# A change to a kernel

A Trainium2 kernel in raw Bass. Each change is traced through the code before it is run; then its result is given, and at the end why.

## The inputs

From the reference program:

~~~python
D_MODEL = 2048
BATCH = 1
SEQ = 256
DEPTH = 1
CTX_LEN = 256
GRID_W = 64
CHUNK = 128
EPS = 1e-6
ADA_CHUNKS = 6
R_HEADS = 8
R_DK = 64
R_DV = 128
R_QK = R_HEADS * R_DK
R_WIDTH = R_HEADS * R_DV
ROPE_BASE = 10000.0
M_HEADS = 4
M_DK = 128
M_DV = 256
M_QK = M_HEADS * M_DK
M_WIDTH = M_HEADS * M_DV
M_CONV = 3
M_N_GATES = 2 * 2 * M_HEADS
P_HEADS = 8
P_NKEYS = 128
P_EXPERTS = P_NKEYS * P_NKEYS
P_DQ = 256
P_TOPK = 16
P_BLOCK = 128
IN_SPLITS = (R_QK, R_QK, R_WIDTH, R_WIDTH, M_QK, M_QK, M_WIDTH, M_WIDTH, M_N_GATES, D_MODEL, D_MODEL)
IN_COLS = 2 * R_QK + 2 * R_WIDTH + 2 * M_QK + 2 * M_WIDTH + M_N_GATES + 2 * D_MODEL
N_MEM = 256
NEG = -1e30
POOL_WINDOWS = (2, 4, 8, 16)
POOL_GROUPS = 4
POOL_GW = D_MODEL // 8
POOL_W = POOL_GROUPS * POOL_GW
SWA_CONFIGS = ((128, 1), (512, 4), (2048, 16))
SWA_GROUPS = 3
SWA_HPG = 4
SWA_HEADS = SWA_GROUPS * SWA_HPG
HEAD_DIM = 128
SWA_QKV = SWA_HEADS * HEAD_DIM
SWA_OUT = SWA_HPG * HEAD_DIM
BLK = 128
GLA_HEADS = 4
def setup_inputs(seed=0):
    out = dict(first_inputs(seed))
    for name, value in second_inputs(seed + 1).items():
        if name != "x":
            out[name + "_2"] = value
    return out
def setup_inputs(seed=0):
    import zlib
    import numpy as np
    out = dict(_drawn_inputs(seed))
    spreads = {}
    factors = {}
    for name, (base, spread) in spreads.items():
        noise = np.random.default_rng([zlib.crc32(name.encode()), seed]).standard_normal(out[name].shape)
        drawn = base * np.exp(spread * noise) if base else spread * noise
        out[name] = jnp.asarray(drawn.astype(out[name].dtype))
    for name, factor in factors.items():
        out[name] = (out[name] * factor).astype(out[name].dtype)
    return out
~~~

## The kernel

This version passes the check below. Parts that the changes do not touch are left out, as marked.

~~~python
from contextlib import ExitStack
import numpy as np
import concourse.bass as bass
from concourse import mybir
F32 = mybir.dt.float32
F32R = mybir.dt.float32r
U32 = mybir.dt.uint32
ALU = mybir.AluOpType
ACT = mybir.ActivationFunctionType
AX = mybir.AxisListType.X
ds = bass.ds
P = 128
T = 256
TB = T // P
D = 2048
KB = D // P
CG = 512
EPS = 1e-6
SLOTS = 4
TILE_K = 4
R_HEADS, R_DK, R_DV = 8, 64, 128
# ... lines 22 to 28 left out
PEER_H, PEER_K, PEER_TOP = 8, 128, 16
HP = 2 * PEER_H
PICKS = PEER_H * PEER_TOP
# ... lines 32 to 44 left out
class Steps:
    def __init__(self, eng, sem):
        self.eng, self.sem, self.n, self.moved = eng, sem, 0, 0
    def __call__(self, ins):
        ins.then_inc(self.sem, 1)
        self.n += 1
        self.eng.wait_ge(self.sem, self.n + self.moved)
    def enter(self, i, per):
        self.first, self.per, self.moved = self.n, per, i * per
# ... lines 54 to 58 left out
    def sem(name):
        e.phase_sems.append(nc.alloc_semaphore(name=name))
        return e.phase_sems[-1]
# ... lines 62 to 146 left out
def phase_opening(nc, e):
    ring, ps, io = e.ring, e.ps, e.io
    with ExitStack() as ctx:
        sem = phase_semaphores(nc, e)
        sb = lambda name, shape, dt=F32: ctx.enter_context(nc.sbuf_tensor(name, shape, dt))
# ... lines 152 to 273 left out
        def _(act):
# ... lines 275 to 280 left out
            act.dma_start(e.ident[:], io["k_ident"]).then_inc(rows_in, 16)
# ... lines 282 to 291 left out
            for f in range(PAIRS):
                act.wait_ge(x_turned, f + 1)
                act.activation(e.hT[:, 2 * f:2 * f + 2].rearrange("p k t -> p (k t)"), ps[:, 4 + f % 2], ACT.Copy).then_inc(x_out, 1)
            act.wait_ge(ctx_turned_out, PAIRS)
            def modulate_x(k):
                if k not in summed_by_vector:
                    act.activation(x_sum(k), blocks(e.hT[:, k]), ACT.Identity, scale=e.scale1[:, k, 0:1], bias=e.ada[:, k, 0:1])
                else:
                    act.wait_ge(x_summed, summed_by_vector.index(k) + 1)
                act.activation(e.hT_hi[:, k], e.hT[:, k], ACT.Identity, scale=e.scale1[:, k, 0:1], bias=e.ada[:, k, 0:1]).then_inc(h_out, 1)
            def modulate_ctx(k):
                scale, shift = e.scale1[:, k, 1:2], e.ada[:, k, 1:2]
                act.activation(e.ch_sum[k], e.chT[:, k], ACT.Identity, scale=scale, bias=shift)
                act.activation(e.chT_hi[:, k], e.chT[:, k], ACT.Identity, scale=scale, bias=shift).then_inc(ctx_out, 1)
# ... lines 306 to 311 left out
            def columns(c):
                first, at_context = CHUNKS[c]
                if c == N - 1:
                    act.wait_ge(cond_done, ADA2 // SUM_GROUPS)
                    act.wait_ge(gates_kept, 1)
                if c == CONTEXT:
                    act.wait_ge(gates_done, 1)
                for j in range(width[c]):
                    if j < width[c] - 1:
                        act.wait_ge(tb_done, sum(width[:c]) - c + j + 1)
                    else:
                        act.wait_ge(split.free, split.free_after((c + 1) * SLOTS))
                    cols, at = (e.lat[:, j], first) if j < TB else (e.cxt[:, j - TB], at_context)
                    dst, src = cols[:, at:at + CG], out_bank(first_out[c] + j)
                    if first in (MV, MV + CG):
                        at += (first - MV) // M_DV
                        dst = cols[:, at:at + 2 * V_STRIDE].rearrange("p (h e) -> p h e", e=V_STRIDE)[:, :, 0:M_DV]
                        src = src.rearrange("p (h e) -> p h e", e=M_DV)
                    act.activation(dst, src, ACT.Copy).then_inc(cols_out, 1)
# ... lines 331 to 335 left out
                split.write_hi(act, ring, (m, base), m)
                modulate(m * TILE_K)
# ... lines 338 to 347 stand in the diff
            columns(N - 1)
        @block.gpsimd
# ... lines 350 to 364 left out
        def _(pe):
# ... lines 366 to 370 left out
            def dense_piece(m, h, j):
# ... lines 372 to 381 left out
                for kk in range(split.HALF):
                    k = t * TILE_K + h * split.HALF + kk
                    (hi, lo), w_hi, w_lo = lhs(k, j), split.hi[:, at, kk], split.lo[:, at, kk]
                    pe.matmul(out_bank(q), hi, w_hi, start=(k == 0), stop=False, skip_group_check=True)
                    pe.matmul(out_bank(q), hi, w_lo, start=False, stop=False, skip_group_check=True)
                    mm = pe.matmul(out_bank(q), lo, w_hi, start=False, stop=(k == KB - 1), skip_group_check=True)
# ... lines 388 to 402 left out
            def turn_x(f):
                for first, bank, kept, turned in ((0, 4, x_out, x_turned), (TB, 2, ctx_turned_out, ctx_turned)):
                    if f >= 2:
                        pe.wait_ge(kept, f - 1)
                    for kk in range(2):
                        for tb in range(TB):
                            tr = pe.transpose(ps[:, bank + f % 2, (kk * TB + tb) * P:(kk * TB + tb + 1) * P],
                                              normed[first + tb][:, (2 * f + kk) * P:(2 * f + kk + 1) * P], e.ident[:])
                    tr.then_inc(turned, 1)
            def turn_stage(s):
                pe.wait_ge(stage_out, s + 1)
                for i in range(TILE_K):
                    tr = pe.transpose(ps[:, 6 + s % 2, i * P:(i + 1) * P], stage_rows[:, s % 2, i * P:(i + 1) * P], e.ident[:])
                tr.then_inc(stage_turned, 1)
            def gate_columns():
                pe.wait_ge(gate_lo_ready, 1)
                for j, (hi, lo) in enumerate(((lambda k: e.hT_hi[:, k], lambda k: e.hT_lo[:, :, k]), (lambda k: e.chT_hi[:, k], lambda k: e.chT_lo[k]))):
                    for k in range(KB):
                        pe.matmul(ps[0:2 * N_GATES, 1, j * T:(j + 1) * T], w_gate_split[:, k].rearrange("p a n -> p (a n)"), hi(k),
                                  start=(k == 0), stop=(k == KB - 1), skip_group_check=True)
                        mm = pe.matmul(ps[0:N_GATES, 1, j * T:(j + 1) * T], w_gate_hi[:, k], lo(k), start=False, stop=(k == KB - 1), skip_group_check=True)
# ... lines 424 to 435 left out
            pe.transpose(ps[:, 6, 0:92], rows_b[:], e.ident[0:92, 0:92]).then_inc(rows_turned, 1)
            pe.transpose(ps[:, 7, 0:P], rows_a[:], e.ident[:]).then_inc(rows_turned, 1)
# ... lines 438 to 586 left out
class WeightSplit:
# ... lines 588 to 595 left out
    def write_hi(self, act, ring, piece, m, halves=(0, 1)):
        slot, turn = piece
        ring.arrived(act, slot, turn)
        for h in halves:
            act.wait_ge(self.free, m * 2 + (h + 1))
            act.activation(self.hi[:, self.place(slot, h)], ring.tile[:, slot, h * self.HALF:(h + 1) * self.HALF], ACT.Copy).then_inc(self.hi_ready, 1)
# ... lines 602 to 649 left out
def phase_first_block(nc, e):
    ring, ps, io, lat, cxt = e.ring, e.ps, e.io, e.lat, e.cxt
    with ExitStack() as ctx:
        sem = phase_semaphores(nc, e)
        sb = lambda name, shape, dt=F32: ctx.enter_context(nc.sbuf_tensor(name, shape, dt))
# ... lines 655 to 661 left out
        N_COLS, N_OUT = len(COLS), D // CG
# ... lines 663 to 670 left out
        GROUPS = N_COLS + 3 * N_OUT
# ... lines 672 to 734 left out
        LF_AT, SUM_AT = HEAD_AT[2], HEAD_AT[-1] + 1
        R_NORM = SUM_AT + 2
# ... lines 737 to 807 left out
        def _(pe):
# ... lines 809 to 928 left out
            def numerator(n):
# ... lines 930 to 935 left out
                for tb in range(TB):
                    blocks = [j for j in range(J) if j >= TB or j == tb or (j > tb) == (d == 1)]
                    for i, j in enumerate(blocks):
                        begin, end = i == 0, i == len(blocks) - 1
                        weight = ew[:, n % 2, j, tb * P:(tb + 1) * P]
# ... lines 941 to 952 left out
            def turn_merged(f):
# ... lines 954 to 956 left out
                for a in range(2):
                    for tb in range(TB):
                        tr = pe.transpose(ps[:, fill_bank(f), a * T + tb * P:a * T + (tb + 1) * P],
                                          gate_r(f // 2)[:, tb, (f % 2 * 2 + a) * P:(f % 2 * 2 + a + 1) * P], e.ident[:])
# ... lines 961 to 995 left out
        def _(act):
            def columns(g):
                act.wait_ge(split.free, split.free_after(M0 + tiles_at_end[g]))
                if g == 0:
                    act.wait_ge(kdec_ready, 2)
                if g == 1:
                    act.wait_ge(state_done, 1)
                for i in range(2):
                    if g == 7 + i:
                        act.wait_ge(normed, 2)
                if g == N_COLS - 1:
                    act.wait_ge(y_ready, 1)
                for tb in range(TB):
                    act.activation(cols_at[g][:, tb], ps[:, 2 * (g % 2) + tb], cols_fn[g]).then_inc(cols_out, 1)
# ... lines 1010 to 1015 left out
            def below_max(n):
# ... lines 1017 to 1021 left out
                for j in range(J):
                    x = act.activation(ew[:, n % 2, j], max_rows[:, r], ACT.Exp, scale=-1.0, bias=us[:, j, r:r + 1])
                x.then_inc(exp_ready, 1)
            def copy_hi(f, turned_sem, at, out_sem):
                act.wait_ge(turned_sem, f + 1)
                for a in range(2):
                    x = act.activation(at(2 * f + a), ps[:, fill_bank(f), a * T:(a + 1) * T].rearrange("p (b t) -> p b t", b=TB), ACT.Copy)
# ... lines 1029 to 1035 left out
            for m in range(SLOTS_ALL):
                if m + 1 < SLOTS_ALL:
                    split.write_hi(act, ring, ((m + 1) % SLOTS, base + (m + 1) // SLOTS), M0 + m + 1)
# ... lines 1039 to 1049 stand in the diff
                    if m == TURN_AT[f]:
                        act.wait_ge(turn_done, f + 1)
                        act.activation(turned[:, f].rearrange("p a t -> p (a t)"), ps[:, turn_bank[f]], ACT.Copy,
                                       scale=R_DK ** -0.5 if f in (2, 3) else 1.0).then_inc(turn_out, 1)
                if m == STATE_AT + 1:
                    act.wait_ge(state_done, 1)
                    act.activation(state, ps[:, V:V + 2].rearrange("p b (h e) -> p (b h) e", e=R_DV), ACT.Copy).then_inc(state_out, 1)
                for h in range(R_HEADS):
                    if m == OUT_AT[h]:
                        act.wait_ge(y_done, h + 1)
                        act.activation(ret_y[:, :, h * R_DV:(h + 1) * R_DV], ps[:, V + h % 2, 0:T].rearrange("p (b e) -> p b e", b=TB),
                                       ACT.Copy).then_inc(y_out, 1)
                for h in range(R_HEADS):
                    if m == HEAD_AT[h] - 1:
                        act.wait_ge(dlog_ready, h + 1)
# ... lines 1065 to 1073 stand in the diff
                        act.wait_ge(conv_ready, i + 1)
                        act.activation(convs[i][3], convs[i][3], ACT.Silu).then_inc(silu_out, 1)
                if m == SUM_AT + 2:
# ... lines 1077 to 1101 left out
            act.activation(ps[:, 6, 0:1], e.ident[:, 0:1], ACT.Sqrt)
        @block.vector
        def _(dve):
# ... lines 1105 to 1135 left out
            def weigh_ret(h):
                dve.wait_ge(dexp_ready, h + 1)
                for s in range(TB):
                    on = dti[:, h % 2, s, s * P:(s + 1) * P]
                    x = dve.tensor_tensor(on, on, e.ident[:], ALU.add)
# ... lines 1141 to 1375 left out
def phase_peer(nc, e):
    ring, ps, io, TOP = e.ring, e.ps, e.io, PEER_TOP
    with ExitStack() as ctx:
        sem = phase_semaphores(nc, e)
        sb = lambda name, shape, dt=F32: ctx.enter_context(nc.sbuf_tensor(name, shape, dt))
        base, N, NB = ring.turn, HP * PEER_K // CG, CG // P
        GROUPS, ROWS = TB * PICKS // 2, 4
        next_turn = base + N + 2 * MEM_W // CG
        PER_TB, PER_ROUTE = GROUPS // TB, TOP // 2
        ROUTES, R_PICKS = GROUPS // PER_ROUTE, TOP
# ... lines 1386 to 1389 left out
        PARTS, SPREAD_FROM = 4, 6
# ... lines 1391 to 1395 left out
        query_ends = lambda G: [u for u, part in query_parts(G) if part == PARTS - 1] if G >= 0 else []
        def lists_at(r):
            return 8 * r - 6 if r < PEER_H else 8 * PEER_H - 6 + 6 * (r - PEER_H)
        down, up = nc.alloc_sbuf_tensor_at("down_rows", [P, ROWS, D], F32, offset=e.split2_at), sb("up_rows", [P, ROWS, D])
        scores, acc = sb("key_scores", [P, HP, TB, PEER_K]), sb("expert_sum", [P, D])
# ... lines 1401 to 1414 left out
        expert, weight = sb("picked_experts", [P, TB * PICKS], U32), sb("picked_weights", [P, TB * PICKS])
        dots, share = (sb(f"pick_{n}", [P, TB * PICKS]) for n in ("dots", "share"))
        gelu = dots
# ... lines 1418 to 1427 left out
        THIRD_CHUNK, third_query = EARLY_CHUNK + 1, acc[:].rearrange("p (a n) -> p a n", a=TILE_K)
        gt2_row, GATE_ROW = spare_tile[0:1].rearrange("p a n -> p (a n)"), PER_TB - 8
        query_tile = lambda n, s: early_query[s] if n == EARLY_CHUNK else third_query if n == THIRD_CHUNK and s == 0 else ring.tile[:, s]
        diag_even, diag_odd = (lambda G: diag[:, 2 + G % 2]), (lambda G: diag[:, G % 2])
# ... lines 1432 to 1437 left out
        g_pre, xn = mem[0], (h2[:, 0], up[:, 0])
# ... lines 1439 to 1443 left out
        square_out = ps[:, 0:4].rearrange("p b n -> p (b n)")
        x1_ready, x1_squared = sem("x1_ready"), sem("x1_squared")
# ... lines 1446 to 1452 stand in the diff
        lists_read, shifted, exp_done = sem("lists_read"), sem("softmax_shifted"), sem("softmax_exp")
        picks_ready, weights_ready, go = sem("picks_ready"), sem("weights_ready"), sem("gather_go")
        down_landed = [sem(f"down_landed{s}") for s in range(ROWS)]
        up_landed = [sem(f"up_landed{s}") for s in range(ROWS)]
        dot_done, share_ready, diag_ready = sem("dot_done"), sem("share_ready"), sem("diag_ready")
        even_added, odd_added, sum_taken = sem("even_added"), sem("odd_added"), sem("sum_taken")
        gt2_first_in = sem("gt2_first_in")
        rows_spread, rows_out, x2_ready, x2_squared, xf_ready, xf_squared = sem("tail_rows_spread"), sem("tail_rows_out"), sem("x2_ready"), sem("x2_squared"), sem("xf_ready"), sem("xf_squared")
        x2_var, x2_root, bank_summed = sem("x2_var_ready"), sem("x2_root_ready"), sem("bank_summed")
        rows_in, xn_ready, xn_turned, hi_out, lo_out = sem("tail_rows_in"), sem("pre_xn_ready"), sem("pre_xn_turned"), sem("pre_hi_out"), sem("pre_lo_out")
        mem_in, mem_squares, mem_var, mem_root = sem("mem_in"), sem("mem_squares"), sem("mem_var"), sem("mem_root")
# ... lines 1464 to 1469 left out
        TAIL = PER_TB
# ... lines 1471 to 1478 left out
        XN = XF + 7
        ROW_AT = (XF - 2, XF + 3, XF + 5)
# ... lines 1481 to 1487 stand in the diff
            query_source = lambda n, s: k_tile(io["peer_query"][0], s, slice(n * CG, (n + 1) * CG))
            for s in (3, 1, 0, 2):
                if s == 1:
                    sp.wait_ge(e.split.free, e.split.free_after(e.split_tiles))
                if s == 0:
                    sp.dma_start(third_query, query_source(THIRD_CHUNK, 0)).then_inc(third_query_in, 16)
# ... lines 1494 to 1503 left out
            sp.wait_ge(dot_done, PICKS)
# ... lines 1505 to 1510 left out
            sp.wait_ge(dot_done, TB * PICKS)
# ... lines 1512 to 1527 left out
        def _(pool):
            for G in range(GROUPS):
# ... lines 1530 to 1535 left out
                for p in (2 * G, 2 * G + 1):
                    if p >= ROWS:
                        pool.wait_ge(dot_done, p - ROWS + 1)
                        pool.sem_inc(go, 1)
                    pool.indirect_dma_start(down[:, p % ROWS], None, io["peer_down"][0],
                                            bass.IndirectOffsetOnAxis(ap=expert[:, p:p + 1], axis=0)).then_inc(down_landed[p % ROWS], 16)
                if G == 0:
                    pool.wait_ge(turned, KEYS_TURNED)
                for p in (2 * G, 2 * G + 1):
                    if G >= 2:
                        pool.wait_ge(odd_added if p % 2 else even_added, G - 1)
                        pool.sem_inc(go, 1)
                    pool.indirect_dma_start(up[:, p % ROWS], None, io["peer_up"][0],
                                            bass.IndirectOffsetOnAxis(ap=expert[:, p:p + 1], axis=0)).then_inc(up_landed[p % ROWS], 16)
            for f in range(FILLS_X - 1):
                pool.wait_ge(x2_ready, 1 + f + 1)
                pool.tensor_tensor(part(e.x[:, 1], f), part(acc[:], f), part(final_g, f), ALU.mult).then_inc(xf_ready, 1)
# ... lines 1553 to 1556 left out
        def _(pe):
            def query(u, parts):
# ... lines 1559 to 1561 left out
                for s in parts:
# ... lines 1563 to 1567 left out
                    elif nb == 0 and n == THIRD_CHUNK and s == 0:
                        pe.wait_ge(third_query_in, 16)
# ... lines 1570 to 1592 left out
            def turn_keys(n, f):
                if n >= 2:
                    pe.wait_ge(turned_out, n - 1)
                for a in range(4):
                    tr = pe.transpose(ps[:, 4 + n % 2, a * P:(a + 1) * P], keys(4 * f + a), e.ident[:])
                tr.then_inc(turned, 1)
            def turn_h2(n, tb, g):
# ... lines 1600 to 1602 left out
                for a in range(4):
                    tr = pe.transpose(ps[:, 4 + n % 2, a * P:(a + 1) * P], h2[:, tb, (4 * g + a) * P:(4 * g + a + 1) * P], e.ident[:])
                tr.then_inc(turned, 1)
            def turn_xn(tb, f):
# ... lines 1607 to 1610 left out
                for a in range(4):
                    tr = pe.transpose(ps[:, fill_bank(tb, f), a * P:(a + 1) * P], xn[tb][:, (4 * f + a) * P:(4 * f + a + 1) * P], e.ident[:])
                tr.then_inc(xn_turned, 1)
            def early_products(t):
                ring.arrived(pe, t, next_turn)
                for kk in range(TILE_K):
                    k = t * TILE_K + kk
                    mm = pe.matmul(ps[:, 0], e.hT[:, k, P:2 * P], ring.tile[:, t, kk], start=(k == 0), stop=False, skip_group_check=True)
                if t == EARLY - 1:
                    mm.then_inc(early_done, 1)
            def first_tile(t):
                split = e.split2
                pe.wait_ge(lo_out, FILLS_X + t + 1)
                for h in range(2):
# ... lines 1625 to 1629 left out
                    for kk in range(split.HALF):
                        k = t * TILE_K + h * split.HALF + kk
                        (hi, lo), w_hi, w_lo = e.h_split(k, 1), split.hi[:, at, kk], split.lo[:, at, kk]
                        pe.matmul(ps[:, 1], hi, w_hi, start=(k == 0), stop=False, skip_group_check=True)
                        pe.matmul(ps[:, 1], hi, w_lo, start=False, stop=False, skip_group_check=True)
                        mm = pe.matmul(ps[:, 1], lo, w_hi, start=False, stop=False, skip_group_check=True)
                    mm.then_inc(split.free, 1)
            def last_product(t, h, kk):
# ... lines 1638 to 1640 left out
                pe.matmul(e.last_bank(1), hi, w_hi, start=False, stop=False, skip_group_check=True)
                pe.matmul(e.last_bank(1), hi, w_lo, start=False, stop=False, skip_group_check=True)
                mm = pe.matmul(e.last_bank(1), lo, w_hi, start=False, stop=(k == KB - 1), skip_group_check=True)
# ... lines 1644 to 1667 left out
            for u in range(2, 4):
                score(u)
# ... lines 1670 to 1690 stand in the diff
                    mm.then_inc(odd_added, 1)
                for u in query_ends(G - 1):
# ... lines 1693 to 1695 left out
                if 0 <= G - MEM_TURN < KB // 2:
# ... lines 1697 to 1700 left out
                    for a in range(2):
                        for tb in range(TB):
                            tr = pe.transpose(ps[:, f % 2, (a * TB + tb) * P:(a * TB + tb + 1) * P], mem[tb][:, (2 * f + a) * P:(2 * f + a + 1) * P], e.ident[:])
                    tr.then_inc(mem_turned, 1)
                if 0 <= G - KV < KV_PIECES:
# ... lines 1706 to 1711 left out
                    for kk in range(KV_K):
                        k = t * KV_K + kk
                        for n in range(N_KV):
                            mm = pe.matmul(ps[:, 2 * n + tb], memT[:, k, tb * P:(tb + 1) * P], kv_tile(s)[:, kk, n], start=(k == 0), stop=(k == KB - 1),
                                           skip_group_check=True)
# ... lines 1717 to 1720 left out
                if G == GATE_ROW:
# ... lines 1722 to 1724 left out
                    for b in range(FILLS_X):
                        mm = pe.matmul(ps[:, b], e.ident[0:1, 0:1].to_broadcast([1, P]), part(gt2_row, b), start=True, stop=True)
                    mm.then_inc(gt2_row_spread, 1)
                for i in range(3):
                    if G == ROW_AT[i]:
# ... lines 1730 to 1734 left out
                        for b in range(FILLS_X):
                            mm = pe.matmul(ps[:, b], e.ident[32 * i:32 * i + 1, 32 * i:32 * i + 1].to_broadcast([1, P]), part(row(i), b), start=True, stop=True)
# ... lines 1737 to 1751 left out
        def _(act):
            step = e.act_step
            def copy_query(u):
# ... lines 1755 to 1762 left out
                act.activation(qT[:, u % 2, cols], ps[:, u % 2, cols], ACT.Copy).then_inc(q_out, 1)
            def copy_score(u):
                i, tbs = UNITS[u]
                act.wait_ge(s_done, u + 1)
                cols = slice(tbs[0] * P, (tbs[-1] + 1) * P)
                act.activation(scores[:, i].rearrange("p b k -> p (b k)")[:, cols], ps[:, 2 + u % 2, cols], ACT.Copy).then_inc(s_out, 1)
            def copy_keys(n, f):
                act.wait_ge(turned, n + 1)
                act.activation(keysT[:, 4 * f:4 * f + 4].rearrange("p a k -> p (a k)"), ps[:, 4 + n % 2], ACT.Copy).then_inc(turned_out, 1)
            def copy_h2(n, tb, g):
                act.wait_ge(turned, n + 1)
                act.activation(e.hT[:, 4 * g:4 * g + 4, tb * P:(tb + 1) * P], ps[:, 4 + n % 2].rearrange("p (a t) -> p a t", a=4),
                               ACT.Copy).then_inc(turned_out, 1)
            def softmax_exp(r):
                w = weight[:, r * R_PICKS:(r + 1) * R_PICKS]
                act.wait_ge(shifted, r + 1)
                act.activation(w, w, ACT.Exp).then_inc(exp_done, 1)
            def copy_hi(tb, f):
# ... lines 1781 to 1783 left out
                if tb == 0 and f < EARLY:
                    act.activation(e.hT[:, 4 * f:4 * f + 4, P:2 * P], turned_xn, ACT.Copy).then_inc(full_out, 1)
                act.activation(e.hT_hi[:, 4 * f:4 * f + 4, tb * P:(tb + 1) * P], turned_xn, ACT.Copy).then_inc(hi_out, 1)
# ... lines 1787 to 1805 left out
            for u in range(2, 4):
                copy_score(u)
# ... lines 1808 to 1837 stand in the diff
                        softmax_exp(r)
                if G == GATE_ROW + 1:
                    act.wait_ge(gt2_row_spread, 1)
                    act.activation(gt2_first, square_out, ACT.Copy).then_inc(gt2_first_in, 1)
# ... lines 1842 to 1844 left out
                for i in range(3):
                    if G == ROW_AT[i] + 1:
# ... lines 1847 to 1849 left out
                        act.activation(spread[i], square_out, ACT.Copy).then_inc(rows_out, 1)
# ... lines 1851 to 1869 left out
                if 0 <= G - MEM_SCALE < TB:
                    j = G - MEM_SCALE
                    act.wait_ge(mem_inverse, 1)
                    act.activation(mem[j], mem[j], ACT.Copy, scale=mem_rstd[:, j:j + 1]).then_inc(mem_normed, 1)
                if 0 <= G - (MEM_TURN + 1) < KB // 2:
                    f = G - (MEM_TURN + 1)
                    act.wait_ge(mem_turned, f + 1)
                    act.activation(memT[:, 2 * f], ps[:, f % 2, 0:T], ACT.Copy, scale=e.cols_b[:, 72 + 2 * f:73 + 2 * f])
                    act.activation(memT[:, 2 * f + 1], ps[:, f % 2, T:2 * T], ACT.Copy, scale=e.cols_b[:, 73 + 2 * f:74 + 2 * f]).then_inc(mem_turned_out, 1)
                if G == KV + KV_PIECES + 1:
                    act.wait_ge(kv_tb_done, 1)
                    act.wait_ge(ring.used, used_after((N + N_KV) * SLOTS, base))
                    for n in range(N_KV):
                        for tb in range(TB):
                            act.activation(e.kv[:, tb, n * CG:(n + 1) * CG], ps[:, 2 * n + tb], ACT.Copy).then_inc(kv_out, 1)
                if 0 <= G - (XN + 2) < FILLS_X:
                    copy_hi(0, G - (XN + 2))
            act.activation(unused[:], e.ident[:, 0:1], ACT.Sqrt)
            act.wait_ge(dot_done, TB * PICKS)
            e.split2.write_hi(act, ring, next_tile(0), 0, halves=(0,))
            for f in range(FILLS_X):
                act.wait_ge(x2_ready, 1 + f + 1)
                act.activation(part(up[:, 1], f), part(acc[:], f), ACT.Square, accum_out=parts[:, 0, f:f + 1]).then_inc(x2_squared, 1)
                if f:
                    act.wait_ge(xf_ready, 1 + f)
                    act.activation(part(up[:, 0], f - 1), part(e.x[:, 1], f - 1), ACT.Square, accum_out=parts[:, 1, f - 1:f]).then_inc(xf_squared, 1)
            act.wait_ge(xf_ready, 1 + FILLS_X)
            act.activation(part(up[:, 0], FILLS_X - 1), part(e.x[:, 1], FILLS_X - 1), ACT.Square, accum_out=parts[:, 1, FILLS_X - 1:]).then_inc(xf_squared, 1)
# ... lines 1898 to 1905 left out
        def _(dve):
# ... lines 1907 to 1914 left out
            def pair_list(r):
# ... lines 1916 to 1918 left out
                dve.tensor_tensor(weight[:, r * R_PICKS:(r + 1) * R_PICKS], best[:], best[:, 0:1].to_broadcast([P, TOP]), ALU.subtract).then_inc(shifted, 1)
# ... lines 1920 to 1957 left out
            def normalize(r):
                w = weight[:, r * R_PICKS:(r + 1) * R_PICKS]
# ... lines 1960 to 1962 left out
                dve.tensor_scalar(w, w, total[:], None, ALU.mult).then_inc(weights_ready, 1)
            def add_even(G):
# ... lines 1965 to 1976 stand in the diff
            def variance_xf(tb):
                step(dve.scalar_tensor_tensor(var[:, 1, tb:tb + 1], sums[:, 1, tb:tb + 1], 1.0 / D, inverse[:, tb:tb + 1], ALU.mult, ALU.mult))
# ... lines 1979 to 2014 left out
            for G in range(GROUPS):
                for p in (2 * G, 2 * G + 1):
                    dve.wait_ge(down_landed[p % ROWS], in_turn(p))
                    dve.tensor_tensor_reduce(down[:, p % ROWS], down[:, p % ROWS], h2[:, G // PER_TB], 1.0, 0.0, ALU.mult, ALU.add,
                                             dots[:, p:p + 1]).then_inc(dot_done, 1)
                for r in range(1, ROUTES):
# ... lines 2021 to 2025 left out
                    if at == 4:
                        normalize(r)
                    if at in (0, 1):
                        key_list(r, at)
                if G == TAIL:
                    dve.wait_ge(even_added, PER_TB)
                    dve.wait_ge(odd_added, PER_TB)
                    dve.wait_ge(gt2_first_in, 1)
                    dve.tensor_tensor(gt2_first, up_sum, gt2_first, ALU.mult).then_inc(sum_taken, 1)
# ... lines 2035 to 2041 stand in the diff
                    dve.wait_ge(rows_out, 1)
                    dve.tensor_tensor(xf_first, e.x[:, 0], final_g, ALU.mult).then_inc(xf_ready, 1)
# ... lines 2044 to 2054 left out
                if G == MEM_SCALE - 3:
                    dve.wait_ge(mem_squares, TB)
                    dve.tensor_scalar(mem_rstd[:], mem_ss[:], 1.0 / D, EPS, ALU.mult, ALU.add).then_inc(mem_var, 1)
                if G == MEM_SCALE - 1:
                    dve.wait_ge(mem_root, 1)
                    dve.reciprocal(mem_rstd[:], mem_rstd[:]).then_inc(mem_inverse, 1)
            dve.wait_ge(even_added, GROUPS - 1)
            dve.wait_ge(rows_out, 2)
            step(dve.tensor_tensor(acc[:], acc[:], gt2, ALU.mult))
            step(dve.tensor_tensor(e.x[:, 1], e.x[:, 1], acc[:], ALU.add))
            for f in range(FILLS_X):
                dve.wait_ge(bank_summed, f + 1)
                step(dve.tensor_tensor(ps[:, 4 + f], ps[:, 4 + f], part(gt2, f), ALU.mult))
                dve.tensor_tensor(part(acc[:], f), ps[:, 4 + f], part(e.x[:, 1], f), ALU.add).then_inc(x2_ready, 1)
            dve.wait_ge(x2_ready, 1 + FILLS_X)
            dve.wait_ge(xf_ready, 1 + FILLS_X - 1)
            dve.tensor_tensor(part(e.x[:, 1], FILLS_X - 1), part(acc[:], FILLS_X - 1), part(final_g, FILLS_X - 1), ALU.mult).then_inc(xf_ready, 1)
# ... lines 2072 to 2091 left out
def phase_second_projection(nc, e):
    ring, ps, io, p2 = e.ring, e.ps, e.io, e.p2
    with ExitStack() as ctx:
        sem = phase_semaphores(nc, e)
        sb = lambda name, shape, dt=F32: ctx.enter_context(nc.sbuf_tensor(name, shape, dt))
# ... lines 2097 to 2142 left out
        G, W = len(POOL_WINDOWS), 2 * P
# ... lines 2144 to 2355 left out
        def _(act):
            X, Y, U = 4, 5, 7
            def copy_out(n):
                act.wait_ge(o_done, n + 1)
                act.activation(p2[:, :, q_at(n):q_at(n) + P], ps[:, head_bank(n), 0:T].rearrange("p (b c) -> p b c", b=TB), ACT.Copy).then_inc(o_out, 1)
            def copy_qk(n):
# ... lines 2362 to 2367 left out
                act.activation(qk(n)[:, T:2 * T], ps[:, head_bank(n), T:2 * T], ACT.Copy).then_inc(qk_out, 1)
# ... lines 2369 to 2373 left out
            def copy_ex(n):
# ... lines 2375 to 2377 left out
                if n < NSWA:
                    act.activation(exT(n)[:, 0], ps[:, head_bank(n), 0:T], ACT.Copy)
                    act.activation(exT(n)[:, 1, P:T], ps[:, head_bank(n), T + P:2 * T], ACT.Copy).then_inc(ex_out, 1)
                else:
                    act.activation(exT(n).rearrange("p s t -> p (s t)"), ps[:, head_bank(n)], ACT.Copy).then_inc(ex_out, 1)
# ... lines 2383 to 2390 left out
            for m in range(SLOTS_ALL):
                if m + 1 > EARLY:
                    split.write_hi(act, ring, ((m + 1) % SLOTS, base + (m + 1) // SLOTS), m + 1)
                if m == 2 * SLOTS + 1:
                    act.wait_ge(lr_in, 16)
                    act.activation(w_lr_hi, w_lr, ACT.Copy).then_inc(lr_hi_ready, 1)
# ... lines 2397 to 2414 left out
                for h in range(H):
# ... lines 2416 to 2421 left out
                    if m == Z_AT[h] + 2:
                        act.wait_ge(rest_ready, h + 1)
                        act.activation(shrink(h), u, ACT.Exp, scale=1.0 / TAU).then_inc(exps, 1)
                        act.activation(grow(h), u, ACT.Exp, scale=-1.0 / TAU).then_inc(exps, 1)
                        act.activation(rest(h), rest(h), ACT.Exp, scale=1.0 / TAU).then_inc(exps, 1)
                    if m == GLA_AT[h] + 1:
                        act.wait_ge(kd_turned, h + 1)
                        act.activation(kd_tok(h), ps[:, U, 0:T].rearrange("p (b n) -> p b n", b=TB), ACT.Copy).then_inc(kd_out, 1)
# ... lines 2430 to 2441 left out
                for g in range(G):
                    if m == POOL_AT[g]:
# ... lines 2444 to 2447 left out
                        act.activation(pooled_T, ps[:, X], ACT.Copy).then_inc(pooled_out, 1)
        @block.vector
        def _(dve):
            step = e.dve_step
            Y, V, U = 5, 6, 7
            def columns(c):
                dve.wait_ge(split.free, split.free_after((c + 1) * SLOTS))
                for tb in range(TB):
                    dve.tensor_scalar(p2[:, tb, CHUNKS[c]:CHUNKS[c] + CG], ps[:, 2 * (c % 2) + tb], 1.0, None, ALU.mult).then_inc(cols_out, 1)
# ... lines 2457 to 2611 left out
def phase_second_merge(nc, e):
    ring, ps, io, p2 = e.ring, e.ps, e.io, e.p2
    with ExitStack() as ctx:
        sem = phase_semaphores(nc, e)
        sb = lambda name, shape: ctx.enter_context(nc.sbuf_tensor(name, shape, F32))
# ... lines 2617 to 2754 left out
        def _(act):
            def copy_hi(fill):
                act.wait_ge(turned, fill + 1)
                act.activation(hi_of(fill), bank_blocks(e, 6 + fill % 2), ACT.Copy).then_inc(hi_out, 1)
# ... lines 2759 to 2864 left out
def build(nc, io, out):
    with ExitStack() as ctx:
        sb = lambda name, shape, dt=F32: ctx.enter_context(nc.sbuf_tensor(name, shape, dt))
        rounded = lambda name, shape, at: nc.alloc_sbuf_tensor_at(name, shape, F32R, offset=at)
        sem = lambda name: ctx.enter_context(nc.semaphore(name))
        e = Shared()
        e.io, e.out = io, out
        e.ps = ctx.enter_context(nc.psum_tensor("banks", [P, 8, CG], F32))
# ... lines 2873 to 2878 left out
        e.ident = sb("identity", [P, P])
# ... lines 2880 to 2939 left out
~~~

## The check

Each version is built for the chip and then run in the instruction-level simulator with its race detector on. The run must end, and the outputs must be finite and agree with the reference within bounds. A version can fail by a data race, a semaphore race, a deadlock, NaN or inf, wrong values, a read of memory that it has not written, or a refusal by the build. The simulator fills memory that was never written with NaN and refuses most reads of bytes that still belong to an earlier tile.

## Change 1, to the kernel above

~~~diff
--- before.py
+++ after.py
@@ -338,10 +338,10 @@
             act.dma_start(e.gate_bias[:], io["m_gate_bias"][0].rearrange("a b c -> (a b c)").partition_broadcast(P)).then_inc(e.gate_bias_in, 16)
             act.dma_start(w_gate, w_in[:, MG:MG + N_GATES].rearrange("(k p) n -> p k n", p=P)).then_inc(gates_in, 16)
             for m in range(TILES):
+                if m % SLOTS == 0 and m:
+                    columns(m // SLOTS - 1)
                 if m >= SLOTS - 1:
                     split.write_hi(act, ring, ((m + 1) % SLOTS, base + (m + 1) // SLOTS), m + 1)
-                if m % SLOTS == 0 and m:
-                    columns(m // SLOTS - 1)
                 if m == 2 * SLOTS:
                     act.wait_ge(gates_in, 16)
                     act.activation(w_gate_hi, w_gate, ACT.Copy).then_inc(gate_hi_ready, 1)
@@ -1039,11 +1039,11 @@
                 for g in range(N_COLS):
                     if m == columns_at(g):
                         columns(g)
-                if m == 0:
+                if m == 1:
                     log_sigmoid_on_scalar(act, ls_sems, 1, ru, rw, lg)
                     act.wait_ge(tables, 64)
                     act.activation(rope_bank, rope, ACT.Copy).then_inc(rope_out, 1)
-                if m == 2:
+                if m == 3:
                     act.wait_ge(expo_ready, 1)
                     act.activation(dec, dec, ACT.Exp).then_inc(dec_ready, 1)
                 for f in range(8):
@@ -1065,9 +1065,9 @@
                         act.activation(dti[:, h % 2], dti[:, h % 2], ACT.Exp).then_inc(dexp_ready, 1)
                 if m == LF_AT:
                     log_sigmoid_on_scalar(act, ls_sems, 2, mu, mw, lf)
-                if m == R_NORM:
+                if m == R_NORM + 1:
                     square(1, by_head(ret_y, R_HEADS), sq_of(r_sq, R_HEADS))
-                if m == R_NORM + 1:
+                if m == R_NORM + 2:
                     root(1, r_stat)
                 for i in range(len(convs)):
                     if m == CONV_AT + i // PER_SLOT:
@@ -1446,7 +1446,7 @@
         var_ready, root_ready = sem("var2_ready"), sem("root2_ready")
         h2_ready, turned, turned_out = sem("h2_ready"), sem("h2_turned"), sem("h2_turned_out")
         early_query_in = [sem(f"early_query_in{s}") for s in range(len(early_query))]
-        third_query_in = sem("third_query_in")
+        third_query_in, odd_share_ready = sem("third_query_in"), sem("odd_share_ready")
         gt2_row_in, gt2_row_spread = sem("gt2_row_in"), sem("gt2_row_spread")
         q_done, q_out, s_done, s_out = sem("q_done"), sem("q_out"), sem("s_done"), sem("s_out")
         first_lists_read, first_picks = sem("first_lists_read"), sem("first_picks_ready")
@@ -1481,7 +1481,8 @@
         row = lambda i: h2[32 * i:32 * i + 1, 0]
         spread = (final_g, gt2, g_pre)
         in_turn = lambda p: 16 * (p // ROWS + 1)
-        diags = lambda G: 2 * (G + 1) if G < PER_TB else PER_TB + G + 1 + (G == GROUPS - 1)
+        PAIRED, BY_TENSOR = 2, PER_TB + 8
+        diags = lambda G: 2 * (G + 1 - PAIRED) if G < BY_TENSOR else BY_TENSOR - 2 * PAIRED + G + 1 + (G == GROUPS - 1)
         block = ctx.enter_context(phase_block(nc, e))
         @block.sync
         def _(sp):
@@ -1670,21 +1671,23 @@
             query(4, range(PARTS // 2))
             for G in range(GROUPS):
                 p = 2 * G + 1
-                by_tensor = G < PER_TB or G == GROUPS - 1
-                if by_tensor:
+                if PAIRED <= G < BY_TENSOR or G == GROUPS - 1:
                     pe.wait_ge(diag_ready, diags(G) - 1)
                     pe.wait_ge(up_landed[(p - 1) % ROWS], in_turn(p - 1))
+                    if G == PER_TB:
+                        pe.wait_ge(sum_taken, 1)
                     for b in range(4):
-                        mm = pe.matmul(ps[:, 4 + b], diag_even(G), up[:, (p - 1) % ROWS, b * CG:(b + 1) * CG], start=(G == 0), stop=False, skip_group_check=True)
-                    if G < PER_TB:
+                        mm = pe.matmul(ps[:, 4 + b], diag_even(G), up[:, (p - 1) % ROWS, b * CG:(b + 1) * CG], start=(G == PER_TB), stop=False, skip_group_check=True)
+                    if G < GROUPS - 1:
                         mm.then_inc(even_added, 1)
-                pe.wait_ge(up_landed[p % ROWS], in_turn(p))
-                pe.wait_ge(diag_ready, diags(G))
-                if G == PER_TB:
-                    pe.wait_ge(sum_taken, 1)
+                if G < PAIRED:
+                    pe.wait_ge(even_added, G + 1)
+                else:
+                    pe.wait_ge(up_landed[p % ROWS], in_turn(p))
+                    pe.wait_ge(diag_ready, diags(G))
                 for b in range(4):
-                    mm = pe.matmul(ps[:, 4 + b], diag_odd(G), up[:, p % ROWS, b * CG:(b + 1) * CG],
-                                   start=(G == PER_TB), stop=(G % PER_TB == PER_TB - 1), skip_group_check=True)
+                    mm = pe.matmul(ps[:, 4 + b], e.ident[:] if G < PAIRED else diag_odd(G), up[:, p % ROWS, b * CG:(b + 1) * CG],
+                                   start=(G == 0), stop=(G % PER_TB == PER_TB - 1), skip_group_check=True)
                     if G == GROUPS - 1:
                         mm.then_inc(bank_summed, 1)
                 if G < GROUPS - 1:
@@ -1808,30 +1811,28 @@
             act.activation(unused[:], e.ident[:, 0:1], ACT.Gelu)
             for G in range(GROUPS):
                 first = 2 * G
-                if G < GROUPS - 1:
-                    act.wait_ge(dot_done, first + 2)
-                    step(act.activation(gelu[:, first:first + 2], dots[:, first:first + 2], ACT.Gelu))
-                else:
-                    act.wait_ge(dot_done, first + 1)
-                    step(act.activation(gelu[:, first:first + 1], dots[:, first:first + 1], ACT.Gelu))
+                act.wait_ge(dot_done, first + 1)
+                step(act.activation(gelu[:, first:first + 1], dots[:, first:first + 1], ACT.Gelu))
                 if G % PER_ROUTE == 0:
                     act.wait_ge(weights_ready, G // PER_ROUTE + 1)
                 act.activation(share[:, first:first + 1], gelu[:, first:first + 1], ACT.Copy, scale=weight[:, first:first + 1]).then_inc(share_ready, 1)
-                if G < PER_TB or G == GROUPS - 1:
+                if PAIRED <= G < BY_TENSOR or G == GROUPS - 1:
                     act.wait_ge(share_ready, G + 1)
-                    if 2 <= G < PER_TB:
+                    if PAIRED + 2 <= G < BY_TENSOR:
                         act.wait_ge(even_added, G - 1)
                     act.activation(diag_even(G), e.ident[:], ACT.Copy, scale=share[:, first:first + 1]).then_inc(diag_ready, 1)
-                if G == GROUPS - 1:
-                    act.wait_ge(dot_done, first + 2)
-                    step(act.activation(gelu[:, first + 1:first + 2], dots[:, first + 1:first + 2], ACT.Gelu))
-                step(act.activation(share[:, first + 1:first + 2], gelu[:, first + 1:first + 2], ACT.Copy, scale=weight[:, first + 1:first + 2]))
-                if G >= 2:
+                act.wait_ge(dot_done, first + 2)
+                step(act.activation(gelu[:, first + 1:first + 2], dots[:, first + 1:first + 2], ACT.Gelu))
+                odd_share = act.activation(share[:, first + 1:first + 2], gelu[:, first + 1:first + 2], ACT.Copy, scale=weight[:, first + 1:first + 2])
+                if G < PAIRED:
+                    odd_share.then_inc(odd_share_ready, 1)
+                else:
+                    step(odd_share)
                     act.wait_ge(odd_added, G - 1)
-                act.activation(diag_odd(G), e.ident[:], ACT.Copy, scale=share[:, first + 1:first + 2]).then_inc(diag_ready, 1)
+                    act.activation(diag_odd(G), e.ident[:], ACT.Copy, scale=share[:, first + 1:first + 2]).then_inc(diag_ready, 1)
+                for u in query_ends(G - 2):
+                    copy_score(u)
                 for u in query_ends(G - 1):
-                    copy_score(u)
-                for u in query_ends(G):
                     copy_query(u)
                 for r in range(1, ROUTES):
                     if G == lists_at(r) + 3:
@@ -1965,12 +1966,19 @@
                 p = 2 * G
                 dve.wait_ge(share_ready, G + 1)
                 dve.wait_ge(up_landed[p % ROWS], in_turn(p))
-                if G == PER_TB:
-                    dve.wait_ge(sum_taken, 1)
+                if G == BY_TENSOR:
                     dve.tensor_scalar(acc[:], up[:, p % ROWS], share[:, p:p + 1], None, ALU.mult).then_inc(even_added, 1)
                 else:
                     dve.wait_ge(even_added, G)
                     dve.scalar_tensor_tensor(acc[:], up[:, p % ROWS], share[:, p:p + 1], acc[:], ALU.mult, ALU.add).then_inc(even_added, 1)
+            def pair_rows(G):
+                p = 2 * G
+                dve.wait_ge(odd_share_ready, G + 1)
+                dve.wait_ge(up_landed[(p + 1) % ROWS], in_turn(p + 1))
+                step(dve.tensor_scalar(up[:, (p + 1) % ROWS], up[:, (p + 1) % ROWS], share[:, p + 1:p + 2], None, ALU.mult))
+                dve.wait_ge(share_ready, G + 1)
+                dve.wait_ge(up_landed[p % ROWS], in_turn(p))
+                dve.scalar_tensor_tensor(up[:, (p + 1) % ROWS], up[:, p % ROWS], share[:, p:p + 1], up[:, (p + 1) % ROWS], ALU.mult, ALU.add).then_inc(even_added, 1)
             def variance_x2(tb):
                 step(dve.tensor_scalar(var[:, 0, tb:tb + 1], sums[:, 0, tb:tb + 1], 1.0 / D, EPS, ALU.mult, ALU.add))
                 step(dve.reciprocal(inverse[:, tb:tb + 1], var[:, 0, tb:tb + 1]))
@@ -2035,7 +2043,9 @@
                 if G == TAIL + 1:
                     dve.wait_ge(sum_taken, 1)
                     dve.tensor_tensor(e.x[:, 0], e.x[:, 0], gt2_first, ALU.add).then_inc(x2_ready, 1)
-                if PER_TB <= G < GROUPS - 1:
+                if G < PAIRED:
+                    pair_rows(G)
+                if BY_TENSOR <= G < GROUPS - 1:
                     add_even(G)
                 if G == XF:
                     dve.wait_ge(x2_squared, 1)
~~~

### Trace

1. Hunks in order.
- Opening, scalar queue: `columns(m // SLOTS - 1)` moves ahead of `split.write_hi` of tile m+1. Touches split slots, banks, `cols_out`.
- First block, scalar queue: log-sigmoid and rope copy move from m 0 to 1, `dec` Exp from 2 to 3.
- First block: `square(1,...)` and `root(1,...)` move one tile later.
- Peer: new semaphore `odd_share_ready`.
- `PAIRED, BY_TENSOR = 2, 72` and new `diags`.
- PE: even rows multiplied for G 2..71 and 127. Groups 0 and 1 use `e.ident` on one combined row. Banks 4..7, `even_added`, `odd_added`.
- Scalar queue: Gelu split per pick, diagonals from G=2, query and score copies one group later.
- DVE: `add_even` starts at 72 and loses the `sum_taken` wait; `pair_rows` is new.
- DVE loop: `pair_rows` for G<2, `add_even` for 72..126.

2. Opening. At m=4, `columns(0)` waits `free_after(4)`, tiles 0..3. Tile 4 was written at m=3 by `write_hi(..., m + 1)`, so tiles 0..3 need nothing from the moved call. At m=8, `columns(1)` needs tiles to 7 and tile 8 is written. The gate work at m=8 follows `columns(1)` in both versions. Where PE calls `gate_columns` is left out. The printed part closes.

3. First block. `columns(0)` waits `kdec_ready` 2. Could it now precede the `dec` Exp at m=3? `columns_at` is left out; nothing printed establishes a cycle. The same applies to `normed` and R_NORM: the vector schedule is left out.

4. Sizes: GROUPS = 2*128/2 = 128, PER_TB = 64, ROWS = 4. `diags(2)` = 2, matching diag_even(2) then diag_odd(2). `diags(71)` = 140, matching 70 groups of two. `diags(72)` = 72-4+73 = 141. `diags(127)` = 68+128+1 = 197; the real count is 140 + 55 + 2 = 197. Closed.

5. Groups 0 and 1. `pair_rows(0)`: `odd_share_ready` 1, row 1 landed 16, the row scaled in place under `step`, then `share_ready` 1, row 0 landed, `scalar_tensor_tensor` into row 1, `even_added` 1. Both SBUF inputs start at partition 0. PE waits `even_added` G+1 and multiplies the identity with row 1, start=True at G=0. For G=1, rows 2 and 3, `even_added` 2. Can PE's increment at G=2 come before DVE's second? No: PE passed `pe.wait_ge(even_added, G + 1)` = 2 at G=1. Pool refills row 0 for p=4 after `even_added` 1 and row 1 for p=5 after `odd_added` 1, which is PE's completed matmul. Closed.

6. PSUM banks. Group 0 starts them; G=1..63 accumulate; G=63 stops. At G=64 PE waits `sum_taken` before the even matmul, which has start=True, and the odd matmul has start=False. DVE at TAIL=64 waits `even_added` 64 and `odd_added` 64 before reading `up_sum`. Closed.

7. Diagonal reuse. diag_even slot is 2+G%2. G=2,3 are first uses; G=4 waits `even_added` 3, which means group 2 is done. diag_odd at G=4 waits `odd_added` 3, again group 2. G=127 reuses slot 3 from group 71, and the queue already waited `odd_added` 125. Closed.

8. Scalar copies. Query ends of G-1 are copied at G, score ends of G-2 at G, after PE could score at G-1. DVE's key lists from G=2 need score copies; `query_parts` and `key_list` waits are left out, so no cycle is established.

9. `even_added` as one count from two engines. Increments: DVE for G=0,1 (1,2), PE for G=2..71 (3..72), DVE for G=72..126 (73..127). The first handover is ordered by step 5. Is the second, at G=72? DVE's lines are `dve.wait_ge(share_ready, G + 1)` = 73, `dve.wait_ge(up_landed[p % ROWS], in_turn(p))` with p=144, row 0, then `if G == BY_TENSOR: dve.tensor_scalar(acc[:], ...).then_inc(even_added, 1)`. The `wait_ge(even_added, G)` is in the else branch only.

10. Test whether those two waits imply PE's group 71 even increment. Row 0 for p=144 is issued after pool waits `even_added` G-1 = 71, which means group 70. PE's increment for group 71 needs `up_landed` of row 2 (p=142) and diag_even(71). Row 2's DMA has its own semaphore, and row 0 landing does not show that PE's matmuls of group 71 have read row 2.
The share side: the scalar queue reaches share(72) after diag_odd(71), whose wait is `odd_added` 70, group 69. Its wait at diag_even(71) is `even_added` 70. The printed query copies at iteration 71 need the query ends of group 70. None needs PE's group 71 matmuls.

11. Among DVE's other printed waits before the add at G=72: `even_added` and `odd_added` 64 at TAIL, `sum_taken` at TAIL+1, `down_landed` of the dots, which depends on `dot_done`. In the removed version the handover was at G=64 and carried `sum_taken`, which follows `even_added` 64. That wait went, and nothing replaces it at 72. XF and lines 2044 to 2054 are left out, but the printed waits on row spreads (ROW_AT = XF-2 for a DVE wait at XF) lag PE and come after the add in the same iteration.

12. Consequence with values: `even_added` = 71 after PE's group 70. PE group 71 and DVE group 72 can both raise it next. Pool at G=73 waits `even_added` 72 before refilling row 2 (p=146), which PE reads for p=142. DVE's increment can meet this wait while PE has not read row 2. DVE's own wait of 73 at G=73 needs both, so only the 72 wait is ambiguous. The overwrite of row 2 under PE is a data race that follows from it, but the ambiguous wait is met first.

13. Remaining places. The end of the `even_added` count: DVE waits 127, reached after G=126; G=127 does not increment. `acc` is first written at 72, later than before, so third-query reads are no closer. `odd_share_ready` is raised twice, by the scalar queue alone. Operands are legal: fp32 identity as stationary, SBUF tensors at DVE.

14. Weighing. The pair path, diagonal counts and bank starts close. The schedule shifts in the earlier phases rest on unseen lines and show no fault. The second handover of `even_added` from PE to DVE lacks an order, and the pool's wait for 72 can be met by either engine's increment. The forecast is a semaphore race in the peer phase near group 72.

Verdict before the run: it fails with a semaphore race (chance of passing: 10 in 100).

### Result

The version failed with a semaphore race.

~~~text
SemaphoreRace: DVE (I-15469) increments semaphore 155:even_added from 72 to 73 and is not ordered after Pool (I-9485)'s wait for it >= 72, which can be met by PE (I-11935) (incremented it to 72) and also by this update: on hardware the wait may pass after either.
~~~

## Trying a fix

Steps 9 to 12 found it. Pool (I-9485) waits for `even_added` 72, which PE (I-11935) supplies in group 71, while DVE (I-15469) adds group 72 without having waited for that increment. The repair places DVE's first tail increment after PE's last counted one.

~~~diff
--- before.py
+++ after.py
@@ -1968,4 +1968,5 @@
                 dve.wait_ge(up_landed[p % ROWS], in_turn(p))
                 if G == BY_TENSOR:
+                    dve.wait_ge(even_added, G)
                     dve.tensor_scalar(acc[:], up[:, p % ROWS], share[:, p:p + 1], None, ALU.mult).then_inc(even_added, 1)
                 else:
~~~

DVE now waits for 72 before it raises `even_added` to 73, so its update follows every increment that Pool's wait counted. The other handover, at group 2, is already ordered by PE's wait for 2. PE's group 71 needs only dots and shares of group 71, so no printed cycle arises. The left-out waits of PE and a later fault that the race hid remain the risks, and they are the smaller weight. Chance of passing: 85 in 100.

The patched version passed the check.

The pass confirms that the added wait cures the fault: DVE's first tail increment now follows PE's last one. It does not show how a chip behaves, since the patched version was not run on one. DVE's add of group 72 can no longer overlap PE's even matmuls of group 71; the rest of the change stays. The forecast's "needs only dots and shares of group 71" is false: `diag_even(71)` also waits for `even_added` 70, and PE waits for `up_landed`.

## Why change 1 failed

An increment that a wait did not count is safe when it is ordered after that wait, or after the increments that the wait counted. The message applies this rule to Pool's wait.

In the kernel before the change the handover stood at `G == PER_TB`, behind `dve.wait_ge(sum_taken, 1)`. DVE raises that semaphore after its own wait for `even_added` 64, so its first increment could not replace PE's last one.

A chip could be harmed too: the failing code lets the DMA overwrite row 2 under PE's matmuls, and the Trainium skill's overview says that the engines synchronise only through semaphores.

The trace in hindsight. Steps 9, 10 and 12 decided it: the increments 1 to 2, 3 to 72 and 73 to 127, the missing wait in the `BY_TENSOR` branch, and Pool's wait for 72 at G=73. These steps hold.

The counts of step 4 and the end of `even_added` hold as well: 2 + 70 + 55 = 127.

The second fault in step 12, the overwrite of row 2, is absent from the patched version, where the count cannot pass 71 by DVE's increment before PE has finished its even matmuls of group 71. Steps 2, 3, 8 and 11 rested partly on left-out lines. The patch touches none of the moved calls of the opening and the first block, nor the query and score copies, so its pass closes the doubts of steps 2, 3 and 8 for the simulator. The message closes that of step 11, since it reports that the handover has no such order.

To carry over. When a change moves the point where increments of one semaphore pass from one engine to another, check whether the new engine's first increment is ordered after the old engine's last one. Where it is not, list every wait that the two could meet in either order, and check that the increment is ordered after each such wait or after the increments which that wait counts.
